# A change to a kernel

A Trainium2 kernel in Tile for eight cores. Each change is traced through the code before it is run; then its result is given, and at the end why.

## The inputs

From the reference program:

~~~python
D_MODEL = 1024
BATCH = 1
SEQ = 256
DEPTH = 1
HEAD_DIM = 64
N_HEADS_SB = 8
N_HEADS_MOBA = 8
D_SB = N_HEADS_SB * HEAD_DIM
D_MOBA = N_HEADS_MOBA * HEAD_DIM
SB_Q_BLOCK = 128
MOBA_BLOCK = 256
MOBA_TOPK = 3
MOBA_Q_CHUNK = 16
REL_BUCKETS = 32
REL_MAX_DIST = 128
N_EXPERTS = 32
TOP_K = 4
D_EXPERT = D_MODEL
SWIGLU_LIMIT = 7.0
SWIGLU_ALPHA = 1.702
RMS_EPS = 1e-6
IN_SPLIT_POINTS = (D_SB, 2 * D_SB, 3 * D_SB, 3 * D_SB + D_MOBA, 3 * D_SB + 2 * D_MOBA, 3 * D_SB + 3 * D_MOBA, 3 * D_SB + 3 * D_MOBA + D_MODEL)
D_IN_PROJ = 3 * D_SB + 3 * D_MOBA + 2 * D_MODEL
kernel_name = "hybrid_stickbreak_moba_moe_block"
_gather_blocks = jax.vmap(jax.vmap(lambda blk, idx: blk[idx]))
_drawn_inputs = setup_float32
def setup_float32(seed: int = 0) -> dict:
    key = jax.random.key(0)
    ks = jax.random.split(key, 15)
    f32 = jnp.float32
    nrm = lambda k, shape, s: jax.random.normal(k, shape, f32) * s
    return {
        "x": nrm(ks[0], (BATCH, SEQ, D_MODEL), 1.0),
        "norm_mix_g": 1.0 + nrm(ks[1], (DEPTH, D_MODEL), 0.02),
        "w_in": nrm(ks[2], (DEPTH, D_MODEL, D_IN_PROJ), D_MODEL ** -0.5),
        "w_proj_sb": nrm(ks[3], (DEPTH, D_SB, D_MODEL), D_SB ** -0.5),
        "w_proj_moba": nrm(ks[4], (DEPTH, D_MOBA, D_MODEL), D_MOBA ** -0.5),
        "w_out": nrm(ks[5], (DEPTH, D_MODEL, D_MODEL), D_MODEL ** -0.5),
        "rel_bias": nrm(ks[6], (REL_BUCKETS, N_HEADS_MOBA), 0.5),
        "norm_ffn_g": 1.0 + nrm(ks[7], (DEPTH, D_MODEL), 0.02),
        "w_router": nrm(ks[8], (DEPTH, D_MODEL, N_EXPERTS), D_MODEL ** -0.5),
        "b_router": nrm(ks[9], (DEPTH, N_EXPERTS), 0.01),
        "w_gate_up": nrm(ks[10], (DEPTH, N_EXPERTS, D_MODEL, 2 * D_EXPERT), D_MODEL ** -0.5),
        "b_gate_up": nrm(ks[11], (DEPTH, N_EXPERTS, 2 * D_EXPERT), 0.02),
        "w_down": nrm(ks[12], (DEPTH, N_EXPERTS, D_EXPERT, D_MODEL), D_EXPERT ** -0.5),
        "b_down": nrm(ks[13], (DEPTH, N_EXPERTS, D_MODEL), 0.02),
        "norm_final_g": 1.0 + nrm(ks[14], (D_MODEL,), 0.02),
    }
def setup_float32(seed=0):
    import zlib
    import numpy as np
    out = dict(_drawn_inputs(seed))
    spreads = {}
    factors = {'b_gate_up': 5.383, 'b_down': 6.134, 'norm_final_g': 2.876}
    for name, (base, spread) in spreads.items():
        noise = np.random.default_rng([zlib.crc32(name.encode()), seed]).standard_normal(out[name].shape)
        drawn = base * np.exp(spread * noise) if base else spread * noise
        out[name] = __import__('jax').numpy.asarray(drawn.astype(out[name].dtype))
    for name, factor in factors.items():
        out[name] = (out[name] * factor).astype(out[name].dtype)
    return out
def setup_inputs():
    return {k: jnp.asarray(v).astype(jnp.bfloat16) for k, v in setup_float32(0).items()}
~~~

## The kernel

This version passes the check below. Parts that the changes do not touch are left out, as marked.

~~~python
import math
import numpy as np
import ml_dtypes
import concourse.bass as bass
from concourse import mybir
from concourse.kernels.custom_comms.mesh import tile_mesh_einops_device
BF = mybir.dt.bfloat16
F32 = mybir.dt.float32
I32 = mybir.dt.int32
A = mybir.AluOpType
AF = mybir.ActivationFunctionType
AX = mybir.AxisListType
G8 = [list(range(8))]
C8 = ("core_a", "core_b", "hbm")
NEG = -1.0e30
NW = 32
CAP = 64
DEPTH = 3
HPT = BF
def input_shard_spec():
    return {
        "w_gate_up": (None, C8, None, None),
        "b_gate_up": (None, C8, None),
        "w_down": (None, C8, None, None),
        "b_down": (None, C8, None),
        "w_proj_sb": (None, None, C8),
        "w_proj_moba": (None, None, C8),
        "w_out": (None, C8, None),
        "rel_bias": (None, C8),
    }
def _buckets():
    n = np.arange(256)
    nf = np.maximum(n, 1).astype(np.float32)
    large = 16 + (np.log(nf / np.float32(16)) / np.float32(math.log(8)) * np.float32(16)).astype(np.int32)
    large = np.minimum(large, 31)
    return np.where(n < 16, n, large)
def _consts():
    i = np.arange(128)
    ident = np.eye(128, dtype=np.float32)
# ... lines 40 to 49 left out
def overflow(tc, ps, sb, ins, big, hall, gov, bgu, sel, ident, ovt, acc0):
    nc = tc.nc
    hT = sb.tile([128, 8, 256], BF, name="o_hT", tag="B4")
    acc = [sb.tile([128, 1024], F32, name="o_acc", tag=t) for t in ("C4", "F4")]
    ge = sb.tile([128, 2], F32, name="o_ge")
# ... lines 55 to 58 left out
    for k in range(8):
        t = ps.tile([128, 256], BF, name="o_t", tag="hpu", bufs=2)
# ... lines 61 to 64 left out
    dn = ins["w_down"][0]
    def add(y):
        for a in range(2):
            for u in range(2):
                o = acc[a][:, u * 512:(u + 1) * 512]
                nc.vector.scalar_tensor_tensor(out=o, in0=y[2 * a + u][:], scalar=ge[:, a:a + 1], in1=o, op0=A.mult, op1=A.add)
    def ytiles():
        return [ps.tile([128, 512], F32, name="o_y", tag=t, bufs=n) for t, n in (("y20", 1), ("y21", 1), ("hpu", 2), ("hpu", 2))]
    with tc.For_i(0, 4) as e:
        rows = sb.tile([128, 128], BF, name="o_r", tag="tb")
        nc.vector.tensor_copy(ge[:], gov[:, :, bass.ds(e, 1)].rearrange("p a e -> p (a e)"))
        nc.vector.tensor_copy(rows[:], sel[:, bass.ds(e, 1), :].rearrange("p e c -> p (e c)"))
        with tc.For_i(0, 8) as f:
# ... lines 78 to 80 left out
            bg = sb.tile([128, 2, 128], BF, name="o_bg", tag="toep")
            for g in range(2):
                nc.vector.tensor_copy(bg[:, g, :], bgu[:, bass.ds(f * 128 + g * 1024, 128)])
            p = ps.tile([128, 2, 256], F32, name="o_p", tag="hpg", bufs=2)
# ... lines 85 to 88 left out
            g5 = sb.tile([128, 256], F32, name="o_g", tag="E2")
            uu = sb.tile([128, 256], F32, name="o_u", tag="uu")
            th = sb.tile([128, 256], F32, name="o_h", tag="th")
            ac = sb.tile([128, 256], BF, name="o_a", tag="qT")
# ... lines 93 to 105 left out
def kernel(tc, ins, outs):
# ... lines 107 to 114 left out
    with tc.sbuf_pool(name="wpool", bufs=NW) as wpool, tc.sbuf_pool(name="main", bufs=1) as sb:
        xs = sb.tile([128, 2, 1024], BF, name="xs", tag="A4")
        wi = sb.tile([128, 8, 640], BF, name="wi", tag="D10")
        cb = sb.tile([128, 256], BF, name="cb")
        grm = sb.tile([8, 128], BF, name="grm")
        grf = sb.tile([8, 128], BF, name="grf")
        gm = sb.tile([128, 8], F32, name="gm")
        gf = sb.tile([128, 8], F32, name="gf")
        rb = sb.tile([33, 1], BF, name="rb")
        oh = sb.tile([33, 384], BF, name="oh")
        wv = w_in[0].rearrange("(k p) c -> p k c", p=128)
        def wi_load(eng, src, dst, n=64):
            eng.dma_start(out=wi[:, :, dst:dst + n], in_=wv[:, :, bass.ds(pid * n + src, n)])
        nc.vector.memset(rb[:], 1.0)
        nc.sync.dma_start(out=xs[:, 0, :], in_=x[0, 0:128, :])
        nc.scalar.dma_start(out=cb[:], in_=cb_d[:, :])
        nc.gpsimd.dma_start(out=grm[:], in_=ins["norm_mix_g"][0].rearrange("(k p) -> k p", p=128))
        nc.sync.dma_start(out=xs[:, 1, :], in_=x[0, 128:256, :])
        nc.gpsimd.dma_start(out=rb[0:32, :], in_=ins["rel_bias"][:, :])
        nc.gpsimd.dma_start(out=oh[:], in_=oh_d[:, :])
        wi_load(nc.sync, 0, 0)
        wi_load(nc.sync, 1536, 64)
        wi_load(nc.sync, 512, 128)
        wi_load(nc.sync, 2048, 192)
        wi_load(nc.sync, 1024, 256)
        wi_load(nc.sync, 2560, 320)
        wi_load(nc.sync, 3072, 384, 128)
        wi_load(nc.sync, 4096, 512, 128)
        ident = cb[:, 0:128]
        iota = cb[:, 128:192]
        rsum = cb[:, 192:256].rearrange("p (a m) -> p a m", a=2)
        der = sb.tile([128, 6, 128], BF, name="der")
        nones, ones, zmask, tris, ntri, flip = (der[:, n, :] for n in range(6))
        identf = sb.tile([128, 128], F32, name="identf")
        bo = sb.tile([128, 4, 32], F32, name="bo")
        bo1 = sb.tile([128, 32], F32, name="bo1")
        nc.vector.memset(nones, -1.0)
        nc.vector.memset(ones, 1.0)
        def derived():
            nc.gpsimd.affine_select(out=ntri, in_=nones, pattern=[[-1, 128]], base=0, channel_multiplier=1, compare_op=A.is_ge, fill=0.0)
            nc.gpsimd.affine_select(out=flip, in_=ones, pattern=[[1, 128]], base=-127, channel_multiplier=1, compare_op=A.is_equal, fill=0.0)
            nc.gpsimd.tensor_scalar(out=zmask, in0=ntri, scalar1=-NEG, scalar2=None, op0=A.mult)
            nc.gpsimd.tensor_scalar(out=tris, in0=ntri, scalar1=1.0, scalar2=None, op0=A.add)
            nc.gpsimd.tensor_copy(identf[:], ident)
            nc.vector.tensor_reduce(out=bo1[:], in_=ident.rearrange("p (v t) -> p t v", v=4), axis=AX.X, op=A.add)
            nc.vector.tensor_scalar(out=bo[:], in0=bo1[:].unsqueeze(1).broadcast_to([128, 4, 32]), scalar1=1.0 / 1024, scalar2=None, op0=A.mult)
        wp = sb.tile([128, 2, 4, 128], BF, name="wp", tag="wp2")
        wo = sb.tile([128, 1024], BF, name="wo", tag="wo2")
        wr = sb.tile([128, 8, 32], BF, name="wr")
        xo = sb.tile([128, 256], BF, name="xo")
        gqs = {}
        gfn = sb.tile([128, 512], BF, name="gfn")
        gfb, gnb = gfn[:, 0:256], gfn[:, 256:512]
        brb = sb.tile([32, 32], BF, name="brb")
        bgu = sb.tile([128, 2048], BF, name="bgu")
        bdn = sb.tile([128, 1024], BF, name="bdn")
        def late_loads():
            nc.sync.dma_start(out=wp[:, 0], in_=ins["w_proj_sb"][0].rearrange("(p j) c -> p j c", j=4))
            nc.sync.dma_start(out=wp[:, 1], in_=ins["w_proj_moba"][0].rearrange("(p j) c -> p j c", j=4))
            nc.sync.dma_start(out=wo[:], in_=ins["w_out"][0])
        def late_pool_loads():
            nc.gpsimd.memset(bgu[:], 0.0)
            nc.gpsimd.memset(bdn[:], 0.0)
            nc.gpsimd.dma_start(out=grf[:], in_=ins["norm_ffn_g"][0].rearrange("(k p) -> k p", p=128))
            nc.gpsimd.dma_start(out=wr[:], in_=ins["w_router"][0].rearrange("(k p) e -> p k e", p=128))
            nc.gpsimd.dma_start(out=xo[:], in_=x[0, bass.ds(pid * 32, 32)].rearrange("t (v f) -> v t f", v=4))
            gq = gqs[0] = sb.tile([4, 512], BF, name="gq", tag="dg")
            nc.gpsimd.dma_start(out=gq[:, 0:256], in_=ins["norm_ffn_g"][0].rearrange("(v f) -> v f", v=4))
            nc.gpsimd.dma_start(out=gq[:, 256:512], in_=ins["norm_final_g"][:].rearrange("(v f) -> v f", v=4))
            nc.gpsimd.dma_start(out=brb[:], in_=ins["b_router"][0:1, :].broadcast_to([32, 32]))
            nc.gpsimd.dma_start(out=bgu[0:4, :], in_=ins["b_gate_up"][0])
            nc.gpsimd.dma_start(out=bdn[0:4, :], in_=ins["b_down"][0])
        wch = {}
        stream = []
        def wload(key, src, shape):
            t = wpool.tile(shape, BF, name="wt", tag="w")
            d = nc.sync.dma_start(out=t[:], in_=src)
            if len(stream) >= DEPTH:
                tc.add_manual_dep(d.ins, stream[-DEPTH].ins.name, mybir.DependencyInfo(mybir.DependencyClass.Sync, mybir.DependencyReason.DATA))
            stream.append(d)
            wch[key] = t
        def load_gu(e):
            gu = ins["w_gate_up"][0, e].rearrange("(k p) c -> p k c", p=128)
            for k in range(8):
                wload(("g", e, k), gu[:, k, :], [128, 2048])
        def load_dn(e):
            dn = ins["w_down"][0, e].rearrange("(k p) c -> p k c", p=128)
            for u in range(2):
                for f4 in range(2):
                    wload(("d", e, u, f4), dn[:, 4 * f4:4 * f4 + 4, u * 512:(u + 1) * 512], [128, 4, 512])
        def load_dn23():
            dn = ins["w_down"][0].rearrange("e (k p) c -> e p k c", p=128)
            for v in range(4):
                for e in (2, 3):
                    for i, (f0, f1) in enumerate(((0, 6), (6, 8)) if (e, v) == (3, 3) else ((0, 8),)):
                        wload(("d", e, v, i), dn[e, :, f0:f1, v * 256:(v + 1) * 256], [128, f1 - f0, 256])
        late_loads()
        for e in ("g0", "g1", "d0", "d1", "g2"):
            (load_gu if e[0] == "g" else load_dn)(int(e[1]))
        tiny = sb.tile([1, 8], F32, name="tiny")
        nc.vector.memset(tiny[:], 0.0)
        nc.scalar.activation(tiny[:, 0:1], tiny[:, 1:2], AF.Softplus)
        onesf = sb.tile([128, 128], F32, name="onesf")
        nc.vector.memset(onesf[:], 1.0)
        ep = sb.tile([128, 1], F32, name="ep")
        nc.vector.memset(ep[:], 256e-6)
        epp = sb.tile([1, 1], F32, name="epp")
        nc.vector.memset(epp[:], 1.0)
        mh = sb.tile([128, 2], F32, name="mh")
        nc.vector.memset(mh[:], -0.5)
        ovt = sb.tile([128, 2, 1024], BF, name="ovt")
        gTb = sb.tile([128, 256], BF, name="gTb")
        nc.gpsimd.memset(ovt[:], 0.0)
        nc.gpsimd.memset(gTb[:], 0.0)
        yall = sb.tile([128, 2, 4, 256], BF, name="yall", tag="B4")
        hx = sb.tile([128, 2048], BF, name="hx", tag="F4")
        hall = sb.tile([128, 2, 1024], BF, name="hall", tag="A4")
        gall = sb.tile([128, 2, 32], F32, name="gall")
        with tc.psum_pool(name="psA", bufs=8) as ps, tc.collective(replica_groups=G8, shared_outs=[yall[:], hx[:], hall[:], gall[:]], sems=4) as cc:
            def pst(n, dt=F32, p=128):
                return ps.tile([p, n], dt, name="pt", tag="ps")
            xnT = sb.tile([128, 8, 256], BF, name="xnT", tag="C4")
            sq = sb.tile([128, 1024], BF, name="sq", tag="sq")
            ss = sb.tile([128, 2], F32, name="ss")
            rx = sb.tile([128, 2], F32, name="rx")
            for a in range(2):
                nc.scalar.activation(sq[:], xs[:, a, :], AF.Square, scale=1.0 / 32, accum_out=ss[:, a:a + 1])
            g_t = pst(8, BF)
            nc.tensor.transpose(g_t[:], grm[:], ident[0:8, 0:8])
            nc.vector.tensor_copy(gm[:], g_t[:])
            for a in range(2):
                for k4 in range(2):
                    tp = pst(512, BF)
                    for k in range(4):
                        nc.tensor.transpose(tp[:, k * 128:(k + 1) * 128], xs[:, a, (k4 * 4 + k) * 128:(k4 * 4 + k + 1) * 128], ident)
                    nc.vector.tensor_tensor(out=xnT[:, k4 * 4:k4 * 4 + 4, a * 128:(a + 1) * 128], in0=tp[:].rearrange("p (k t) -> p k t", k=4), in1=gm[:, k4 * 4:k4 * 4 + 4].unsqueeze(2).broadcast_to([128, 4, 128]), op=A.mult)
            nc.gpsimd.tensor_scalar(out=ss[:], in0=ss[:], scalar1=1e-6, scalar2=None, op0=A.add)
            powx = nc.gpsimd.tensor_tensor(out=rx[:], in0=ss[:], in1=mh[:], op=A.pow)
            dg = sb.tile([128, 256], F32, name="dg", tag="dg")
            for a in range(2):
                nc.vector.tensor_scalar(out=dg[:, a * 128:(a + 1) * 128], in0=ident, scalar1=rx[:, a:a + 1], scalar2=None, op0=A.mult)
            tb_ps = pst(512)
            nc.tensor.matmul(tb_ps[0:1, 0:384], lhsT=rb[:], rhs=oh[:], start=True, stop=True)
            tb = sb.tile([1, 384], BF, name="tb")
            nc.vector.tensor_copy(tb[:], tb_ps[0:1, 0:384])
            toep = sb.tile([128, 256], BF, name="toep")
            row = tb[0:1, 0:1]
            tsrc = bass.AP(tensor=row.tensor, offset=row.offset, ap=[list(row.ap[0]), [1, 128], [1, 256]])
            tload = nc.gpsimd.dma_start(out=toep[:], in_=tsrc)
            derived()
            with tc.issue_after(tload.ins):
                late_pool_loads()
            q_ps, k_ps = pst(256), pst(256)
            v_ps = pst(256)
            for k in range(8):
                nc.tensor.matmul(q_ps[:], lhsT=wi[:, k, 0:128], rhs=xnT[:, k, :], start=k == 0, stop=k == 7)
            rb_ps = pst(256)
            nc.tensor.matmul(rb_ps[:], lhsT=onesf[:], rhs=dg[:], start=True, stop=True)
            rB = sb.tile([128, 256], F32, name="rB")
# ... lines 274 to 276 left out
            qT = sb.tile([128, 256], BF, name="qT")
            kT = sb.tile([128, 256], BF, name="kT")
            nc.vector.scalar_tensor_tensor(out=qT[:], in0=q_ps[:], scalar=0.125, in1=rB[:], op0=A.mult, op1=A.mult)
            nc.vector.tensor_tensor(out=kT[:], in0=k_ps[:], in1=rB[:], op=A.mult)
            z_ps = pst(512)
            blk = [(0, 0), (0, 1), (1, 1)]
            for i, (kb, qb) in enumerate(blk):
                o = z_ps[:, i * 128:(i + 1) * 128]
                diag = kb == qb
                nc.tensor.matmul(o, lhsT=kT[0:64, kb * 128:(kb + 1) * 128], rhs=qT[0:64, qb * 128:(qb + 1) * 128], start=i == 0, stop=not diag, skip_group_check=True)
                if diag:
                    nc.tensor.matmul(o, lhsT=ident, rhs=zmask, start=False, stop=True, skip_group_check=True)
            s_ps = pst(512)
            nc.tensor.matmul(s_ps[:, 0:128], lhsT=qT[64:128, 0:128], rhs=kT[64:128, 0:128], start=True, stop=False, skip_group_check=True)
            nc.tensor.matmul(s_ps[:, 128:384], lhsT=qT[64:128, 128:256], rhs=kT[64:128, :], start=False, stop=False, skip_group_check=True)
            for a in range(2):
                for k in range(8):
                    nc.tensor.matmul(v_ps[:, a * 128:(a + 1) * 128], lhsT=xnT[:, k, a * 128:(a + 1) * 128], rhs=wi[:, k, 256:384], start=k == 0, stop=k == 7)
            vt = sb.tile([128, 2, 128], BF, name="vt")
            vl = sb.tile([128, 2, 128], BF, name="vl")
            for a in range(2):
                vp = v_ps[:, a * 128:(a + 1) * 128]
                nc.vector.tensor_scalar(out=vt[:, a, :], in0=vp, scalar1=rx[:, a:a + 1], scalar2=None, op0=A.mult)
                nc.vector.scalar_tensor_tensor(out=vl[:, a, :], in0=vp, scalar=rx[:, a:a + 1], in1=vt[:, a, :], op0=A.mult, op1=A.subtract)
            sp = sb.tile([128, 384], BF, name="sp")
            spf = sb.tile([128, 384], F32, name="spf")
            spl = sb.tile([128, 384], BF, name="spl")
            nc.scalar.activation(sp[:], z_ps[:, 0:384], AF.Softplus)
            nc.scalar.activation(spf[:], z_ps[:, 0:384], AF.Softplus)
            nc.scalar.activation(tiny[:, 2:3], spf[0:1, 0:1], AF.Exp)
            nc.vector.tensor_tensor(out=spl[:], in0=spf[:], in1=sp[:], op=A.subtract)
            for s_, last in ((sp, False), (spl, True)):
                nc.tensor.matmul(z_ps[:, 0:128], lhsT=ntri, rhs=s_[:, 0:128], start=False, stop=last, skip_group_check=True)
# ... lines 310 to 314 left out
            mx = sb.tile([128, 2], F32, name="mx")
            sm = sb.tile([128, 2], F32, name="sm")
            pr = sb.tile([128, 384], BF, name="pr")
            rng = [(0, 128), (128, 384)]
            for a, (lo, hi) in enumerate(rng):
                nc.vector.tensor_reduce(out=mx[:, a:a + 1], in_=s_ps[:, lo:hi], axis=AX.X, op=A.max, negate=True)
                nc.scalar.activation(pr[:, lo:hi], s_ps[:, lo:hi], AF.Exp, bias=mx[:, a:a + 1], accum_out=sm[:, a:a + 1])
            at = sb.tile([128, 384], BF, name="at")
            nc.scalar.activation(at[:], z_ps[:, 0:384], AF.Exp)
            atl = sb.tile([128, 384], BF, name="atl")
            nc.scalar.activation(spf[:], z_ps[:, 0:384], AF.Exp)
            nc.vector.tensor_tensor(out=atl[:], in0=spf[:], in1=at[:], op=A.subtract)
            nc.vector.reciprocal(sm[:], sm[:])
            for a, (lo, hi) in enumerate(rng):
                nc.vector.tensor_scalar(out=pr[:, lo:hi], in0=pr[:, lo:hi], scalar1=sm[:, a:a + 1], scalar2=None, op0=A.mult)
            pT_ps = pst(384, BF)
            for i in range(3):
                nc.tensor.transpose(pT_ps[:, i * 128:(i + 1) * 128], pr[:, i * 128:(i + 1) * 128], ident)
            pT = sb.tile([128, 384], BF, name="pT")
            nc.vector.tensor_copy(pT[:], pT_ps[:])
            y_ps = pst(256)
            y2_ps = pst(256)
            for n, (v_, a_) in enumerate(((vt, at), (vl, at), (vt, atl))):
                nc.tensor.matmul(y_ps[0:64, 0:256], lhsT=v_[:, 0, 0:64], rhs=a_[:, 0:256], start=n == 0, stop=n == 2, skip_group_check=True)
                nc.tensor.matmul(y_ps[0:64, 128:256], lhsT=v_[:, 1, 0:64], rhs=a_[:, 256:384], start=False, stop=n == 2, skip_group_check=True)
            for n, v_ in enumerate((vt, vl)):
                nc.tensor.matmul(y2_ps[64:128, 0:256], lhsT=v_[:, 0, 64:128], rhs=pT[:, 0:256], start=n == 0, stop=n == 1, skip_group_check=True)
                nc.tensor.matmul(y2_ps[64:128, 128:256], lhsT=v_[:, 1, 64:128], rhs=pT[:, 256:384], start=False, stop=n == 1, skip_group_check=True)
            yT = sb.tile([128, 256], BF, name="yT")
            nc.scalar.copy(yT[0:64, :], y_ps[0:64, :])
            nc.vector.tensor_copy(yT[64:128, :], y2_ps[64:128, :])
            inc = sum(cc.remote_dma_broadcast_einops(yall[:, m], yT[64 * m:64 * m + 64, :], remote_sem=cc.sems[0], repeat="R (q j) f -> S (R q) j f", sizes={"q": 16, "j": 4}) for m in range(2))
            cc.wait_inc(cc.sems[0], inc, acquire=[yall[:]])
            selv = sb.tile([4, 128], BF, name="selv", tag="tb")
            nc.vector.tensor_copy(selv[:].rearrange("p (v t) -> p v t", v=4), ident[0:4, 0:4].unsqueeze(2).broadcast_to([4, 4, 32]))
            gb_ps = pst(512)
            nc.tensor.matmul(gb_ps[:], lhsT=selv[:], rhs=gqs[0][:], start=True, stop=True)
            nc.scalar.copy(gfn[:], gb_ps[:])
            g_ps = pst(512)
            for m in range(2):
                for k in range(8):
                    nc.tensor.matmul(g_ps[:, m * 256:(m + 1) * 256], lhsT=wi[:, k, 384 + m * 128:512 + m * 128], rhs=xnT[:, k, :], start=k == 0, stop=k == 7)
            ge = sb.tile([128, 512], F32, name="ge", tag="E2")
            nc.vector.tensor_tensor(out=ge[:].rearrange("p (m t) -> p m t", m=2), in0=g_ps[:].rearrange("p (m t) -> p m t", m=2), in1=rB[:].unsqueeze(1).broadcast_to([128, 2, 256]), op=A.mult)
            nc.scalar.activation(ge[:], ge[:], AF.Tanh, scale=0.5)
            m_ps = pst(256)
            m2_ps = pst(256)
            for m, o_ in enumerate((m_ps, m2_ps)):
                for j in range(4):
                    nc.tensor.matmul(o_[:], lhsT=wp[:, m, j, :], rhs=yall[:, m, j, :], start=j == 0, stop=j == 3)
            mg = sb.tile([128, 256], F32, name="mg")
            mg2 = sb.tile([128, 256], F32, name="mg2")
            mT = sb.tile([128, 256], BF, name="mT")
            nc.vector.scalar_tensor_tensor(out=mg[:], in0=ge[:, 0:256], scalar=1.0, in1=m_ps[:], op0=A.add, op1=A.mult)
            nc.vector.scalar_tensor_tensor(out=mg2[:], in0=ge[:, 256:512], scalar=1.0, in1=m2_ps[:], op0=A.add, op1=A.mult)
            mL = sb.tile([128, 256], BF, name="mL")
            nc.vector.tensor_tensor(out=mg[:], in0=mg[:], in1=mg2[:], op=A.add)
            nc.scalar.copy(mT[:], mg[:])
            nc.vector.tensor_tensor(out=mL[:], in0=mg[:], in1=mT[:], op=A.subtract)
            hp = sb.tile([128, 4, 2, 256], HPT, name="hp", tag="C4")
            for hh in range(2):
                for a in range(2):
                    o_ps = pst(512)
                    nc.tensor.matmul(o_ps[:], lhsT=mT[:, a:a + 255:2], rhs=wo[:, hh * 512:(hh + 1) * 512], start=True, stop=False)
                    nc.tensor.matmul(o_ps[:], lhsT=mL[:, a:a + 255:2], rhs=wo[:, hh * 512:(hh + 1) * 512], start=False, stop=True)
                    if a == 0:
                        nc.vector.tensor_copy(hp[:, 2 * hh:2 * hh + 2, a, :], o_ps[:].rearrange("p (v f) -> p v f", v=2))
                    else:
                        nc.scalar.copy(hp[:, 2 * hh:2 * hh + 2, a, :], o_ps[:].rearrange("p (v f) -> p v f", v=2))
            inc = cc.remote_dma_broadcast_einops(hx[:], hp[:].rearrange("p v a f -> p (v a f)"), remote_sem=cc.sems[1], rearrange="R (S p) f -> S (R p) f", sizes={"p": 16})
            cc.wait_inc(cc.sems[1], inc, acquire=[hx[:]])
            hr_ps = pst(256)
            for v in range(4):
                for a in range(2):
                    nc.tensor.matmul(hr_ps[v * 32:(v + 1) * 32, :], lhsT=rsum[:, a, :], rhs=hx[:, v * 512 + a * 256:v * 512 + a * 256 + 256], start=a == 0, stop=a == 1, tile_position=(0, v * 32), skip_group_check=True)
            gf_t = pst(8, BF)
            nc.tensor.transpose(gf_t[:], grf[:], ident[0:8, 0:8])
            nc.vector.tensor_copy(gf[:], gf_t[:])
            wrf = sb.tile([128, 8, 32], F32, name="wrf")
            nc.gpsimd.tensor_tensor(out=wrf[:], in0=wr[:], in1=gf[:].unsqueeze(2).broadcast_to([128, 8, 32]), op=A.mult)
            h = sb.tile([128, 256], F32, name="h")
            nc.vector.scalar_tensor_tensor(out=h[:], in0=hr_ps[:], scalar=0.5, in1=xo[:], op0=A.mult, op1=A.add)
            ssh = sb.tile([128, 1], F32, name="ssh")
            nc.scalar.activation(sq[:, 0:256], h[:], AF.Square, accum_out=ssh[:])
            hT_ps = pst(256)
            for b in range(2):
                nc.tensor.transpose(hT_ps[:, b * 128:(b + 1) * 128], h[:, b * 128:(b + 1) * 128], identf[:])
            rh_ps = pst(1)
            nc.tensor.matmul(rh_ps[:], lhsT=bo[:].rearrange("p v t -> p (v t)"), rhs=ssh[:], start=True, stop=True)
            rh = sb.tile([128, 1], F32, name="rh")
            nc.vector.tensor_scalar(out=rh[:], in0=rh_ps[:], scalar1=1e-6, scalar2=None, op0=A.add)
            nc.gpsimd.tensor_tensor(out=rh[:], in0=rh[:], in1=mh[:, 0:1], op=A.pow)
            hn = sb.tile([128, 256], BF, name="hn")
            hT = sb.tile([128, 256], F32, name="hT")
# ... lines 409 to 411 left out
            for v in range(4):
                inch += cc.remote_dma_broadcast_einops(hall[:, :, v * 256:(v + 1) * 256], hn[v * 32:(v + 1) * 32, :], remote_sem=cc.sems[2], repeat="R (p a) f -> S (R p) a f", sizes={"a": 2, "p": 16})
            l_ps = pst(32)
            for k in range(8):
                lo = k % 2 * 128 + k // 2 * 32
                nc.tensor.matmul(l_ps[0:32, :], lhsT=hT[:, lo:lo + 32], rhs=wrf[:, k, :], start=k == 0, stop=k == 7)
            lg = sb.tile([32, 32], F32, name="lg")
            nc.vector.scalar_tensor_tensor(out=lg[:], in0=l_ps[0:32, :], scalar=rh[0:32, 0:1], in1=brb[:], op0=A.mult, op1=A.add)
            m8 = sb.tile([32, 8], F32, name="m8")
            nc.vector.max(m8[:], lg[:])
            nm = sb.tile([32, 1], F32, name="nm")
            nc.vector.tensor_scalar(out=nm[:], in0=m8[:, 0:1], scalar1=-1.0, scalar2=None, op0=A.mult)
            el = sb.tile([32, 32], F32, name="el")
            nc.scalar.activation(el[:], lg[:], AF.Exp, bias=nm[:])
            sg = sb.tile([32, 1], F32, name="sg")
            eg = sb.tile([32, 32], F32, name="eg")
            nc.vector.scalar_tensor_tensor(out=eg[:], in0=lg[:], scalar=m8[:, 3:4], in1=el[:], op0=A.is_ge, op1=A.mult, accum_out=sg[:])
            nc.vector.reciprocal(sg[:], sg[:])
            gt = sb.tile([32, 32], F32, name="gt")
            nc.vector.tensor_scalar(out=gt[:], in0=eg[:], scalar1=sg[:], scalar2=None, op0=A.mult)
            inc = cc.remote_dma_broadcast_einops(gall[:], gt[:], remote_sem=cc.sems[3], repeat="R (p a) f -> S (R p) a f", sizes={"a": 2, "p": 16})
            cc.wait_inc(cc.sems[3], inc, acquire=[gall[:]])
            cc.wait_inc(cc.sems[2], inch, acquire=[hall[:]])
            gl = sb.tile([128, 2, 4], F32, name="gl")
            nc.vector.tensor_copy(gl[:], gall[:, :, bass.ds(pid * 4, 4)])
            mkb = sb.tile([128, 2, 4], BF, name="mkb")
            nc.vector.tensor_scalar(out=mkb[:], in0=gl[:], scalar1=0.0, scalar2=None, op0=A.is_gt)
            glb = sb.tile([128, 2, 4], BF, name="glb")
# ... lines 440 to 443 left out
            pm = sb.tile([128, 8], F32, name="pm")
# ... lines 445 to 448 left out
            cmax = sb.tile([1, 1], F32, name="cmax")
            nc.vector.tensor_reduce(out=cmax[:], in_=cnt_ps[0:1, :], axis=AX.X, op=A.max)
            cint = sb.tile([1, 1], I32, name="cint")
            nc.vector.tensor_copy(cint[:], cmax[:])
            gov = sb.tile([128, 2, 4], F32, name="gov")
            nc.vector.scalar_tensor_tensor(out=gov[:].rearrange("p a e -> p (a e)"), in0=pm[:], scalar=float(CAP), in1=gl[:].rearrange("p a e -> p (a e)"), op0=A.is_gt, op1=A.mult)
            P = sb.tile([128, 2, 4, CAP], BF, name="P")
            nc.vector.tensor_tensor(out=P[:].rearrange("p a e c -> p (a e) c"), in0=iota.unsqueeze(1).broadcast_to([128, 8, CAP]), in1=pm[:].unsqueeze(2).broadcast_to([128, 8, CAP]), op=A.is_equal)
            big = sb.tile([128, 5120], BF, name="big", tag="D10")
# ... lines 458 to 468 left out
            sel = sb.tile([128, 4, 128], BF, name="sel")
            nc.vector.tensor_copy(sel[:], ident[:, 0:4].unsqueeze(2).broadcast_to([128, 4, 128]))
            PT = sb.tile([128, 2, 256], BF, name="PT", tag="wo2")
# ... lines 472 to 479 left out
            gsl = sb.tile([128, 2], F32, name="gsl")
# ... lines 481 to 486 left out
        with tc.psum_pool(name="psB", bufs=1) as ps:
# ... lines 488 to 490 left out
            def gate_up(e):
                hp2 = [ps.tile([128, 8, CAP], F32, name="hps", tag=t, bufs=2) for t in ("hpg", "hpu")]
                for f in range(16):
                    nc.tensor.matmul(hp2[f // 8][:, f % 8, :], lhsT=bgu[:, f * 128:(f + 1) * 128], rhs=sel[:, e, 0:CAP], start=f % 8 == 0, stop=False, skip_group_check=True)
                for k in range(8):
                    wt = wch[("g", e, k)]
                    for f in range(16):
                        nc.tensor.matmul(hp2[f // 8][:, f % 8, :], lhsT=wt[:, f * 128:(f + 1) * 128], rhs=hg[:, k, e * CAP:(e + 1) * CAP], start=False, stop=k == 7, skip_group_check=True)
                g5 = sb.tile([128, 8, CAP], F32, name="g5", tag="E2")
                uu = sb.tile([128, 8, CAP], F32, name="uu", tag="uu")
                th = sb.tile([128, 8, CAP], F32, name="th", tag="th")
                ac = sb.tile([128, 8, CAP], BF, name="ac", tag="wp2") if e == 2 else sb.tile([128, 8, CAP], BF, name="ac", tag="ac", bufs=2)
                nc.vector.tensor_scalar(out=g5[:], in0=hp2[0][:], scalar1=7.0, scalar2=0.5, op0=A.min, op1=A.mult)
                nc.scalar.activation(th[:], g5[:], AF.Tanh, scale=1.702)
                nc.vector.tensor_scalar(out=uu[:], in0=hp2[1][:], scalar1=7.0, scalar2=-7.0, op0=A.min, op1=A.max)
                nc.vector.scalar_tensor_tensor(out=uu[:], in0=uu[:], scalar=1.0, in1=g5[:], op0=A.add, op1=A.mult)
                nc.vector.scalar_tensor_tensor(out=ac[:], in0=th[:], scalar=1.0, in1=uu[:], op0=A.add, op1=A.mult)
                acs[e] = ac
                th3[0] = th
            def down(j, y2, w, es=(0, 1)):
                for f in range(8):
                    for i in es:
                        nc.tensor.matmul(y2[64 * i:64 * i + 64, :], lhsT=acs[2 * j + i][:, f, :], rhs=w(2 * j + i, f), start=f == 0, stop=f == 7, skip_group_check=True)
            ssf = sb.tile([128, 1], F32, name="ssf")
            yc2 = sb.tile([128, 128], BF, name="yc2", tag="tb")
            accs = {}
            incs = {}
            def acc_of(u, ov):
                tags = ("hpg", "hpu") if u else ("acc0", "acc1")
                accs[u] = [ps.tile([128, 512], F32, name="acc", tag=t, bufs=2 if u else 1) for t in tags]
                for a in range(2):
                    nc.tensor.matmul(accs[u][a][:], lhsT=gTb[:, a * 128:(a + 1) * 128], rhs=bdn[:, u * 512:(u + 1) * 512], start=True, stop=False, skip_group_check=True)
                    if ov:
                        nc.tensor.matmul(accs[u][a][:], lhsT=ident, rhs=ovt[:, a, u * 512:(u + 1) * 512], start=False, stop=False, skip_group_check=True)
            def combine(c0, c1, j):
                u = c0 // 512
                for a in range(2):
                    nc.tensor.matmul(accs[u][a][:, c0 - u * 512:c1 - u * 512], lhsT=PT[:, j, a * 128:(a + 1) * 128], rhs=yb[j][:, c0:c1], start=False, stop=j == 1, skip_group_check=True)
            def send(v):
                res = big[:, 2048 + v * 512:2560 + v * 512]
                nc.vector.tensor_copy(res[:, 0:256], accs[v // 2][0][:, v % 2 * 256:v % 2 * 256 + 256])
                nc.scalar.copy(res[:, 256:512], accs[v // 2][1][:, v % 2 * 256:v % 2 * 256 + 256])
                incs[v] = cc.remote_dma_broadcast_einops(rx2[:, v, :], res, remote_sem=cc.sems[v], rearrange="R (S p) f -> S (R p) f", sizes={"p": 16})
            def receive(v):
                lo = v * 32
                cc.wait_inc(cc.sems[v], incs[v], acquire=[rx2[:, v, :]])
                for a in range(2):
                    nc.tensor.matmul(rr[lo:lo + 32, 0:256], lhsT=rsum[:, a, :], rhs=rx2[:, v, a * 256:(a + 1) * 256], start=False, stop=a == 1, tile_position=(0, lo), skip_group_check=True)
            with tc.manual_schedule(engines={mybir.EngineType.PE}):
                gate_up(0)
                acc_of(0, False)
            E = mybir.EngineType
            over = nc.values_load(cint[0:1, 0:1], engines=[E.PE, E.DVE, E.Activation, E.SP, E.Pool], min_val=0, max_val=256)
            with tc.If(over > CAP):
                overflow(tc, ps, sb, ins, big, hall, gov, bgu, sel, ident, ovt, accs[0])
            rx2 = sb.tile([128, 4, 512], BF, name="rx2", tag="B4")
            fall = sb.tile([128, 4, 2, 256], BF, name="fall", tag="F4")
            yba = sb.tile([128, 2, 1024], BF, name="yba", tag="C4")
            yb = [yba[:, 0, :], yba[:, 1, :]]
            with tc.collective(replica_groups=G8, shared_outs=[rx2[:], fall[:]], sems=8) as cc:
                with tc.manual_schedule(engines={mybir.EngineType.PE}):
# ... lines 552 to 555 left out
                    for u in range(2):
                        y2 = ps.tile([128, 512], F32, name="y2", tag=f"y2{u}")
                        down(0, y2, lambda e, f: wch[("d", e, u, f // 4)][:, f % 4, :])
                        if u == 0:
                            nc.vector.tensor_scalar(out=yb[0][:, 0:512], in0=y2[:], scalar1=gsl[:, 0:1], scalar2=None, op0=A.mult)
                        else:
                            nc.scalar.mul(yb[0][:, 512:1024], y2[:], gsl[:, 0:1])
                    combine(0, 512, 0)
                    acc_of(1, True)
                    combine(512, 1024, 0)
                    gate_up(3)
                    rr = ps.tile([128, 257], F32, name="rr", tag="hpg", bufs=2)
                    nc.tensor.matmul(rr[:, 0:256], lhsT=identf[:], rhs=h[:], start=True, stop=False, skip_group_check=True)
                    rf_ps = rr[:, 256:257]
                    nc.tensor.matmul(rf_ps, lhsT=bo[:].rearrange("p v t -> p (v t)"), rhs=ep[:], start=False, stop=False, skip_group_check=True)
                    nc.scalar.activation(tiny[:, 4:5], th3[0][0:1, 0, 0:1], AF.Sqrt, bias=epp[0:1, :], scale=0.0)
                    def wsl(v, c0=0, c1=256):
                        def w(e, f):
                            i = int((e, v) == (3, 3) and f >= 6)
                            return wch[("d", e, v, i)][:, f - 6 * i, c0:c1]
                        return w
                    for v in range(3):
                        y2 = ps.tile([128, 256], F32, name="y2", tag=f"y2{v % 2}")
# ... lines 579 to 582 left out
                        if v % 2:
                            nc.vector.tensor_scalar(out=yb[1][:, v * 256:v * 256 + 256], in0=y2[:], scalar1=gsl[:, 1:2], scalar2=None, op0=A.mult)
                        else:
                            nc.scalar.mul(yb[1][:, v * 256:v * 256 + 256], y2[:], gsl[:, 1:2])
                    ya = ps.tile([128, 128], F32, name="y2a", tag="y21")
                    yc = ps.tile([128, 128], F32, name="y2b", tag="hpu", bufs=2)
                    down(1, ya[:], wsl(3, 0, 128), (0,))
                    down(1, yc[:], wsl(3, 128, 256), (0,))
                    combine(512, 768, 1)
                    send(2)
                    for f in range(8):
                        for y2, c0 in ((ya, 0), (yc, 128)):
                            nc.tensor.matmul(y2[64:128, :], lhsT=acs[3][:, f, :], rhs=wsl(3, c0, c0 + 128)(3, f), start=f == 0, stop=f == 7, skip_group_check=True)
                    nc.vector.tensor_scalar(out=yb[1][:, 768:896], in0=ya[:], scalar1=gsl[:, 1:2], scalar2=None, op0=A.mult)
                    nc.scalar.mul(yc2[:], yc[:], gsl[:, 1:2])
                    for a in range(2):
                        nc.tensor.matmul(accs[1][a][:, 256:384], lhsT=PT[:, 1, a * 128:(a + 1) * 128], rhs=yb[1][:, 768:896], start=False, stop=False, skip_group_check=True)
                        nc.tensor.matmul(accs[1][a][:, 384:512], lhsT=PT[:, 1, a * 128:(a + 1) * 128], rhs=yc2[:], start=False, stop=True, skip_group_check=True)
                    send(3)
                    for v in range(4):
                        receive(v)
                    nc.scalar.activation(sq[:, 0:256], rr[:, 0:256], AF.Square, accum_out=ssf[:])
                    nc.tensor.matmul(rf_ps, lhsT=bo[:].rearrange("p v t -> p (v t)"), rhs=ssf[:], start=False, stop=True, skip_group_check=True)
                rf = sb.tile([128, 1], F32, name="rf")
                nc.scalar.activation(rf[:], rf_ps, AF.Sqrt)
                rrg = sb.tile([128, 256], F32, name="rrg", tag="uu")
                nc.vector.tensor_tensor(out=rrg[:], in0=rr[:, 0:256], in1=gnb, op=A.mult)
                nc.vector.reciprocal(rf[:], rf[:])
                fo = sb.tile([128, 256], BF, name="fo")
                nc.vector.tensor_scalar(out=fo[:], in0=rrg[:], scalar1=rf[:], scalar2=None, op0=A.mult)
                incf = [cc.remote_dma_broadcast_einops(fall[:, v], fo[v * 32:(v + 1) * 32, :], remote_sem=cc.sems[4 + v], repeat="R (p a) f -> S (R p) a f", sizes={"a": 2, "p": 16}) for v in range(4)]
                ov = out[0].rearrange("(p a) (v f) -> v p a f", a=2, v=4)
                for v in range(4):
                    cc.wait_inc(cc.sems[4 + v], incf[v], acquire=[fall[:, v]])
                    (nc.sync if v % 2 else nc.scalar).dma_start(out=ov[v], in_=fall[:, v])
~~~

## The check

Each version is built for the chip and then run in the instruction-level simulator with its race detector on. The run must end, and the outputs must be finite and agree with the reference within bounds. A version can fail by a data race, a semaphore race, a deadlock, NaN or inf, wrong values, a read of memory that it has not written, or a refusal by the build. The simulator fills memory that was never written with NaN and refuses most reads of bytes that still belong to an earlier tile. Tile gives a tile its slot at its first write; tiles of one tag take their slots in the order in which the code first writes them, while other ready work may be reordered; a deadlock over slots is found when the kernel is built. The race detector takes semaphore waits and drains, with what follows from them, as order. Queue order serves between TensorE's matmuls and transposes, except in the row-tile case below; on another engine it does not order a compute instruction's write after an earlier compute instruction's read, whatever the distance. It also counts as data races, when nothing orders them, two engines on one PSUM bank and 32-partition quadrant, reads included; two matmuls from different row tiles of one tiling mode into one bank and quadrant; and two Pool instructions in which different Q7 cores both read or both write the same 16 partitions, the cores being counted from each operand's start partition. A wait on an engine's compute instruction covers its earlier compute instructions. Most reads of SBUF or PSUM bytes last written under another tensor's name are refused, padding included.

## Change 1, to the kernel above

~~~diff
--- before.py
+++ after.py
@@ -188,10 +188,14 @@
         stream = []
         def wload(key, src, shape):
             t = wpool.tile(shape, BF, name="wt", tag="w")
-            d = nc.sync.dma_start(out=t[:], in_=src)
-            if len(stream) >= DEPTH:
-                tc.add_manual_dep(d.ins, stream[-DEPTH].ins.name, mybir.DependencyInfo(mybir.DependencyClass.Sync, mybir.DependencyReason.DATA))
-            stream.append(d)
+            n = 2 if len(wch) < 20 else 1
+            w = shape[-1] // n
+            for i in range(n):
+                d = nc.sync.dma_start(out=t[..., i * w:(i + 1) * w], in_=src[..., i * w:(i + 1) * w])
+                back = DEPTH + n - 1
+                if len(stream) >= back:
+                    tc.add_manual_dep(d.ins, stream[-back].ins.name, mybir.DependencyInfo(mybir.DependencyClass.Sync, mybir.DependencyReason.DATA))
+                stream.append(d)
             wch[key] = t
         def load_gu(e):
             gu = ins["w_gate_up"][0, e].rearrange("(k p) c -> p k c", p=128)
@@ -223,6 +227,8 @@
         mh = sb.tile([128, 2], F32, name="mh")
         nc.vector.memset(mh[:], -0.5)
         ovt = sb.tile([128, 2, 1024], BF, name="ovt")
+        vz = sb.tile([128, 2, 2, 2, 128], BF, name="vz")
+        nc.gpsimd.memset(vz[:], 0.0)
         gTb = sb.tile([128, 256], BF, name="gTb")
         nc.gpsimd.memset(ovt[:], 0.0)
         nc.gpsimd.memset(gTb[:], 0.0)
@@ -292,14 +298,15 @@
             for a in range(2):
                 for k in range(8):
                     nc.tensor.matmul(v_ps[:, a * 128:(a + 1) * 128], lhsT=xnT[:, k, a * 128:(a + 1) * 128], rhs=wi[:, k, 256:384], start=k == 0, stop=k == 7)
-            vt = sb.tile([128, 2, 128], BF, name="vt")
-            vl = sb.tile([128, 2, 128], BF, name="vl")
-            for a in range(2):
-                vp = v_ps[:, a * 128:(a + 1) * 128]
-                nc.vector.tensor_scalar(out=vt[:, a, :], in0=vp, scalar1=rx[:, a:a + 1], scalar2=None, op0=A.mult)
-                nc.vector.scalar_tensor_tensor(out=vl[:, a, :], in0=vp, scalar=rx[:, a:a + 1], in1=vt[:, a, :], op0=A.mult, op1=A.subtract)
+            def vdiag(n, a):
+                o = vz[:, n, a, 0, 0:1]
+                return bass.AP(tensor=o.tensor, offset=o.offset, ap=[list(o.ap[0]), [132, 2], [8, 16], [1, 4]])
+            for a in range(2):
+                vp = v_ps[:, a * 128:(a + 1) * 128].rearrange("p (m q j) -> p m q j", m=2, j=4)
+                nc.vector.tensor_scalar(out=vdiag(0, a), in0=vp, scalar1=rx[:, a:a + 1], scalar2=None, op0=A.mult)
+                nc.vector.scalar_tensor_tensor(out=vdiag(1, a), in0=vp, scalar=rx[:, a:a + 1], in1=vdiag(0, a), op0=A.mult, op1=A.subtract)
             sp = sb.tile([128, 384], BF, name="sp")
-            spf = sb.tile([128, 384], F32, name="spf")
+            spf = sb.tile([128, 384], F32, name="spf", tag="spf")
             spl = sb.tile([128, 384], BF, name="spl")
             nc.scalar.activation(sp[:], z_ps[:, 0:384], AF.Softplus)
             nc.scalar.activation(spf[:], z_ps[:, 0:384], AF.Softplus)
@@ -333,17 +340,15 @@
             pT = sb.tile([128, 384], BF, name="pT")
             nc.vector.tensor_copy(pT[:], pT_ps[:])
             y_ps = pst(256)
-            y2_ps = pst(256)
-            for n, (v_, a_) in enumerate(((vt, at), (vl, at), (vt, atl))):
-                nc.tensor.matmul(y_ps[0:64, 0:256], lhsT=v_[:, 0, 0:64], rhs=a_[:, 0:256], start=n == 0, stop=n == 2, skip_group_check=True)
-                nc.tensor.matmul(y_ps[0:64, 128:256], lhsT=v_[:, 1, 0:64], rhs=a_[:, 256:384], start=False, stop=n == 2, skip_group_check=True)
-            for n, v_ in enumerate((vt, vl)):
-                nc.tensor.matmul(y2_ps[64:128, 0:256], lhsT=v_[:, 0, 64:128], rhs=pT[:, 0:256], start=n == 0, stop=n == 1, skip_group_check=True)
-                nc.tensor.matmul(y2_ps[64:128, 128:256], lhsT=v_[:, 1, 64:128], rhs=pT[:, 256:384], start=False, stop=n == 1, skip_group_check=True)
+            for n, (v_, a_) in enumerate(((0, at), (1, at), (0, atl))):
+                nc.tensor.matmul(y_ps[:], lhsT=vz[:, v_, 0, 0, :], rhs=a_[:, 0:256], start=n == 0, stop=False, skip_group_check=True)
+                nc.tensor.matmul(y_ps[:, 128:256], lhsT=vz[:, v_, 1, 0, :], rhs=a_[:, 256:384], start=False, stop=False, skip_group_check=True)
+            for v_ in range(2):
+                nc.tensor.matmul(y_ps[:], lhsT=vz[:, v_, 0, 1, :], rhs=pT[:, 0:256], start=False, stop=v_ == 1, skip_group_check=True)
+                nc.tensor.matmul(y_ps[:, 128:256], lhsT=vz[:, v_, 1, 1, :], rhs=pT[:, 256:384], start=False, stop=v_ == 1, skip_group_check=True)
             yT = sb.tile([128, 256], BF, name="yT")
-            nc.scalar.copy(yT[0:64, :], y_ps[0:64, :])
-            nc.vector.tensor_copy(yT[64:128, :], y2_ps[64:128, :])
-            inc = sum(cc.remote_dma_broadcast_einops(yall[:, m], yT[64 * m:64 * m + 64, :], remote_sem=cc.sems[0], repeat="R (q j) f -> S (R q) j f", sizes={"q": 16, "j": 4}) for m in range(2))
+            nc.vector.tensor_copy(yT[:], y_ps[:])
+            inc = cc.remote_dma_broadcast_einops(yall[:].rearrange("p m j f -> p (m j) f"), yT[:], remote_sem=cc.sems[0], repeat="R (q x) f -> S (R q) x f", sizes={"q": 16, "x": 8})
             cc.wait_inc(cc.sems[0], inc, acquire=[yall[:]])
             selv = sb.tile([4, 128], BF, name="selv", tag="tb")
             nc.vector.tensor_copy(selv[:].rearrange("p (v t) -> p v t", v=4), ident[0:4, 0:4].unsqueeze(2).broadcast_to([4, 4, 32]))
@@ -362,7 +367,7 @@
             for m, o_ in enumerate((m_ps, m2_ps)):
                 for j in range(4):
                     nc.tensor.matmul(o_[:], lhsT=wp[:, m, j, :], rhs=yall[:, m, j, :], start=j == 0, stop=j == 3)
-            mg = sb.tile([128, 256], F32, name="mg")
+            mg = sb.tile([128, 256], F32, name="mg", tag="spf")
             mg2 = sb.tile([128, 256], F32, name="mg2")
             mT = sb.tile([128, 256], BF, name="mT")
             nc.vector.scalar_tensor_tensor(out=mg[:], in0=ge[:, 0:256], scalar=1.0, in1=m_ps[:], op0=A.add, op1=A.mult)
@@ -564,10 +569,8 @@
                     acc_of(1, True)
                     combine(512, 1024, 0)
                     gate_up(3)
-                    rr = ps.tile([128, 257], F32, name="rr", tag="hpg", bufs=2)
+                    rr = ps.tile([128, 256], F32, name="rr", tag="hpg", bufs=2)
                     nc.tensor.matmul(rr[:, 0:256], lhsT=identf[:], rhs=h[:], start=True, stop=False, skip_group_check=True)
-                    rf_ps = rr[:, 256:257]
-                    nc.tensor.matmul(rf_ps, lhsT=bo[:].rearrange("p v t -> p (v t)"), rhs=ep[:], start=False, stop=False, skip_group_check=True)
                     nc.scalar.activation(tiny[:, 4:5], th3[0][0:1, 0, 0:1], AF.Sqrt, bias=epp[0:1, :], scale=0.0)
                     def wsl(v, c0=0, c1=256):
                         def w(e, f):
@@ -586,6 +589,8 @@
                             nc.scalar.mul(yb[1][:, v * 256:v * 256 + 256], y2[:], gsl[:, 1:2])
                     ya = ps.tile([128, 128], F32, name="y2a", tag="y21")
                     yc = ps.tile([128, 128], F32, name="y2b", tag="hpu", bufs=2)
+                    rf_ps = ps.tile([128, 1], F32, name="rf_ps", tag="y20")
+                    nc.tensor.matmul(rf_ps[:], lhsT=bo[:].rearrange("p v t -> p (v t)"), rhs=ep[:], start=True, stop=False, skip_group_check=True)
                     down(1, ya[:], wsl(3, 0, 128), (0,))
                     down(1, yc[:], wsl(3, 128, 256), (0,))
                     combine(512, 768, 1)
@@ -602,11 +607,11 @@
                     for v in range(4):
                         receive(v)
                     nc.scalar.activation(sq[:, 0:256], rr[:, 0:256], AF.Square, accum_out=ssf[:])
-                    nc.tensor.matmul(rf_ps, lhsT=bo[:].rearrange("p v t -> p (v t)"), rhs=ssf[:], start=False, stop=True, skip_group_check=True)
+                    rrg = sb.tile([128, 256], F32, name="rrg", tag="uu")
+                    nc.vector.tensor_tensor(out=rrg[:], in0=rr[:, 0:256], in1=gnb, op=A.mult)
+                    nc.tensor.matmul(rf_ps[:], lhsT=bo[:].rearrange("p v t -> p (v t)"), rhs=ssf[:], start=False, stop=True, skip_group_check=True)
                 rf = sb.tile([128, 1], F32, name="rf")
-                nc.scalar.activation(rf[:], rf_ps, AF.Sqrt)
-                rrg = sb.tile([128, 256], F32, name="rrg", tag="uu")
-                nc.vector.tensor_tensor(out=rrg[:], in0=rr[:, 0:256], in1=gnb, op=A.mult)
+                nc.scalar.activation(rf[:], rf_ps[:], AF.Sqrt)
                 nc.vector.reciprocal(rf[:], rf[:])
                 fo = sb.tile([128, 256], BF, name="fo")
                 nc.vector.tensor_scalar(out=fo[:], in0=rrg[:], scalar1=rf[:], scalar2=None, op0=A.mult)
~~~

### Trace

1. Hunks, in order.
 - `wload`: one DMA per weight tile becomes `n` DMAs over slices of the last axis; the manual dependency reaches back `DEPTH + n - 1`.
 - New SBUF tile `vz` [128,2,2,2,128] BF, zeroed by Pool.
 - `vt`, `vl` go; `vdiag` writes strided into `vz`; `spf` gets tag "spf".
 - Value matmuls all go to one `y_ps`; `y2_ps` (psA, tag "ps") goes; `yT` has one DVE copy; one broadcast into `yall` replaces two on `cc.sems[0]`.
 - `mg` moves to tag "spf".
 - `rr` shrinks to 256 columns; `rf_ps` becomes its own tile, tag "y20", written after the v loop.
 - `rrg` (tag "uu") moves before the last `rf_ps` matmul; the `Sqrt` reads `rf_ps[:]`.

2. `wload` counts. The loads run g0 (8), g1 (8), d0 (4), d1 (4), g2 (8), which is 32 tiles for `NW = 32`. `len(wch)` is read before `wch[key] = t`, so tiles 0 to 19 (g0, g1, d0) get n = 2 and the rest n = 1. For g0 k=0, w = 1024: slices 0:1024 and 1024:2048 of [128,2048]. For d0, w = 256: 0:256 and 256:512 of [128,4,512]. Both cover the tile. Later tiles take `0:w`, the whole width, 256 in `load_dn23`.

3. Can the manual edges form a cycle? With n = 2, back = 4: the fifth DMA (tile 2, first half) depends on stream[0], the next on stream[1]. The first d1 DMA has 40 entries behind it and uses stream[-3], entry 37. Every edge points to a DMA already issued. The split tiles are the first occupants of their slots, so no half has an older reader to wait for. A matmul depends on the DMA of each half whose bytes it reads.

4. `vz` addressing. Per partition the strides are n 512, a 256, m 128. `vdiag(n, a)` starts at n·512 + a·256 with `[132, 2], [8, 16], [1, 4]`. First element 0; a middle one (m=0, q=7, j=2) is 58; the last (m=1, q=15, j=3) is 132+120+3 = 255, inside the 256-element block. Since 132 = 128 + 4, m=0 fills columns 8q+j of row m=0, and m=1 fills columns 8q+4+j of row m=1. `vp` as `(m q j)` has shape 2×16×4, the same as the output. Steps after dim 0 stay within the partition, which the Trainium skill's SBUF page requires of an operand.

5. Are the unwritten columns of `vz` defined and ordered? `nc.gpsimd.memset(vz[:], 0.0)` writes all 1024 elements before the DVE writes in code. The hand-built AP keeps `o.tensor` and `o.offset`, so the accesses fall on that tile and its dependencies are tracked. The Pool memset and the DVE writes are a write-after-write pair that Tile orders. The second DVE instruction reads `vdiag(0, a)`, a tracked read after write on disjoint bytes from its output. It has one PSUM input, one SBUF tensor and the scalar `rx`, all legal, and starting at partition 0. The new memset's Pool neighbours zero `ovt` and `gTb`, all starting at partition 0, so the cores cover the same partitions.

6. Value matmuls. `lhsT=vz[:, v_, 0, 0, :]` is [128,128], `rhs=a_[:, 0:256]`, output [128,256]: shapes agree. Trip n=0 has start=True over all 256 columns and 128 partitions, one bank. `y_ps[:, 128:256]` then adds block a=1 with start=False. Trips n=1 and n=2 add (vl, at) and (vt, atl), the old three terms. The moba pass takes m=1 with `pT`, v_=0 and 1, all start=False. No second start can clear the first group's bits. Does the sharing mix the heads? In m=0 rows columns 8q+4+j are zero, and in m=1 rows columns 8q+j are zero, so each output row receives only its own head's sum. `at`, `atl` and `pT` are the operands the old products used, so the zero terms add no new source of NaN.

7. Broadcast layout. Before, channel 4q+j of half m went to partition 16R+q, `yall[:, m, j]`. Now row 8q+4m+j of `yT` splits as `(q x)`, x = 4m+j, and the destination's `(m j)` index is 4m+j. q=0, m=1, j=0: row 4, x=4, `yall[16R, 1, 0]`. q=15, m=1, j=3: row 127, x=7. This matches what `wp[:, m, j, :]` multiplies. Partition steps on an SBUF side are a hazard in the DMA page's rules, but `(q x)` merely enumerates the 128 source partitions in order, so it can stay as dim 0; on the destination, x moves inside the partition's row. `inc` is what this single call returns and is what the wait takes; no second addend is left behind.

8. Does `y2_ps` leaving break the psA rotation? The tag loses one tile. `y_ps` is now read by one DVE copy instead of ACT and DVE on two banks. Lower pressure on eight slots asks for no more slots than before.

9. Tag "spf". `spf` (1536 B) is last read by the `atl` subtraction. `mg` (1024 B) is first written by the gate product on `m_ps`, which needs `yall`, which needs `yT`, which needs `atl`. So the release precedes `mg` without a cycle, and `mg` is written whole before it is read. Space: +2048 for `vz`, −1024 for `vt` and `vl`, −1024 for the tag of `mg`: net zero.

10. `rf_ps` on "y20". In the v loop, `y2` takes y20, y21, y20. `ya` follows on y21 and `rf_ps` on y20. The first `rf_ps` matmul therefore waits for `nc.scalar.mul(yb[1][:, v * 256...` at v=2, the reader of that slot. Could that ACT instruction need PE work placed after `rf_ps` in the manual order? It needs only the v=2 product, already earlier on PE; `send(2)`'s copy needs a later combine. Lines 579 to 582 are left out; the visible reader is enough for the slot. No later y20 tile exists, so the bank can be held until the final Sqrt.

11. `rf_ps` value. start=True on its own bank writes 4·(1/1024)·256e-6 = 1e-6; the last matmul, start=False, adds the mean square from `ssf`. The clear does not reach `rr`, a live tile in another bank. `rr` still begins with start=True on 128 partitions before `receive` accumulates into columns 0:256.

12. `rrg` early. It reads `rr` on DVE while the `Square` reads `rr` on ACT. Is that an unordered bank conflict? The two are in one tensor, and Tile serializes any same-bank pair of two engines within a tensor, reads included; the PSUM page explains why that matters. The final PE matmul now writes y20, so it does not meet the DVE read of `rr`. The "uu" slot was last used by `gate_up(3)`, whose reads feed `acs[3]`, and those precede `receive`. The manual schedule names only PE, so the DVE position is free. `rf_ps[:]` is read by ACT after PE; `rrg` is consumed after its write.

13. Weighing. No fault was followed to an end. The riskiest new accesses are the zero-padded stationary reads of `vz`, closed by `nc.gpsimd.memset(vz[:], 0.0)` with the 132/8/1 steps, and the y20 reuse, closed by the v=2 `scalar.mul`. Remaining doubt sits with the builder's handling of `...` indexing and the wider einops split. The forecast is that the version passes.

Verdict before the run: it passes the check (chance of passing: 87 in 100).

### Result

The version was refused by the build.

~~~text
AssertionError: scalar_tensor_tensor: in1 lowers to [[1024, 128], [132, 2], [8, 16], [1, 4]], which has 3 free dimensions of more than one element; the compiler back end takes at most two besides the partition dimension (contiguous dimensions merge: slice or rearrange the operand so that they do, or issue one scalar_tensor_tensor per outer index) (the compiler back end: "ScalarTensorTensor instruction requires 2D or 3D inputs")
~~~

## Trying a fix

The message rejects operand `in1` of a `scalar_tensor_tensor`: `[1024, 128]` is the partition dimension of `vz`, and `[132, 2], [8, 16], [1, 4]` are three free dimensions, where two are allowed. That operand is `vdiag(0, a)`, introduced by the change. Its dimensions cannot merge: four elements of step 1 do not fill the step of 8, and 16 steps of 8 make 128, not 132. The output `vdiag(1, a)` has the same form, while `vp` is contiguous and merges. Step 4 checked addresses and step 5 called the operands legal, without this count. A repair must keep the layout and give each `scalar_tensor_tensor` at most two free dimensions. Issuing one instruction per m does so for input and output together; the preceding `tensor_scalar` was accepted and can stay. No other printed operand of this instruction has three unmergeable free dimensions.

~~~diff
--- before.py
+++ after.py
@@ -305,5 +305,6 @@
                 vp = v_ps[:, a * 128:(a + 1) * 128].rearrange("p (m q j) -> p m q j", m=2, j=4)
                 nc.vector.tensor_scalar(out=vdiag(0, a), in0=vp, scalar1=rx[:, a:a + 1], scalar2=None, op0=A.mult)
-                nc.vector.scalar_tensor_tensor(out=vdiag(1, a), in0=vp, scalar=rx[:, a:a + 1], in1=vdiag(0, a), op0=A.mult, op1=A.subtract)
+                for m in range(2):
+                    nc.vector.scalar_tensor_tensor(out=vdiag(1, a)[:, m], in0=vp[:, m], scalar=rx[:, a:a + 1], in1=vdiag(0, a)[:, m], op0=A.mult, op1=A.subtract)
             sp = sb.tile([128, 384], BF, name="sp")
             spf = sb.tile([128, 384], F32, name="spf", tag="spf")
~~~

Each m leaves `[8, 16], [1, 4]` on `in1` and the output, and 64 contiguous elements on `vp`. The two instructions together write the same 128 elements as before, at offsets 0 and 132, so the value matmuls and the broadcast see the intended layout. No tile or byte is added. The risks are the slicing of a hand-built access pattern and a later fault hidden by this early refusal, in the broadcast or the y20 reuse; a pass is the likelier result. Chance of passing: 82 in 100.

The patched version passed the check.

The run confirms that one `scalar_tensor_tensor` per `m` is accepted, that slicing the hand-built pattern works, and that no later fault was hidden in the broadcast or the y20 reuse; the patched version was not run on a chip. The patch cures the fault and keeps the whole change, at the price of two more DVE instructions. The try's remark that no other printed operand has three unmergeable free dimensions holds for the other printed `scalar_tensor_tensor` instructions; in the refused one the output `vdiag(1, a)` has them too. The printed code shows no other place to mend. The hunks were run only together, so none is proven alone.

## Why change 1 failed

The rule comes from the message: an input of `scalar_tensor_tensor` may have at most two free dimensions of more than one element besides the partition dimension, counted after contiguous ones merge. The message names only `in1`; whether the output alone would be refused was not tried, since the patch splits both. Before the change, `vt[:, a, :]` and `vl[:, a, :]` were single contiguous runs of 128, and the value product was read the same way, so every operand had one free dimension.

On a chip. The build refuses this version, so no program exists and nothing reaches a chip.

The trace in hindsight. Step 4 computed the offsets correctly and noted the shape 2×16×4, but closed on where elements land, not on how many dimensions an instruction encodes. The false step is step 5: it called the operands "all legal" after checking memory, input count and start partition only. The number of free dimensions was assumed. Merging what merges and counting the rest would have put their legality for this instruction in question. The Trainium skill's page on DVE scalar operands also names a layout, `s3s3d3_tt`, of three 3-D patterns, a hint that operand rank is limited.

Step 13 placed the doubt in `...` indexing and the einops split; the message reports neither, and the patched version passed with both in place. The column arithmetic in steps 4, 6 and 7 holds.

To carry over. When a change hands `scalar_tensor_tensor` a strided input, merge contiguous dimensions and count the free dimensions of more than one element that are left: more than two besides the partition is refused, however correct the addresses are.
